# A change to a kernel

A Trainium2 kernel in raw Bass. Each change is traced through the code before it is run; then its result is given, and at the end why.

## The inputs

From the reference program:

~~~python
D_MODEL = 1024
BATCH = 1
SEQ = 1024
DEPTH = 1
HEAD_DIM = 64
NSA_HEADS = 8
NSA_KV = 2
SWA_HEADS = 8
SWA_KV = 2
SWA_WINDOW = 128
NSA_CMP_LEN = 32
NSA_CMP_STRIDE = 16
NSA_CMP_HIDDEN = 4 * HEAD_DIM
NSA_SEL_LEN = 64
NSA_TOP_N = 16
NSA_WINDOW = 512
BLOCK_Q = 128
SEL_Q_BLOCK = 64
D_FF = 4 * D_MODEL
LN_EPS = 1e-5
NEG_INF = -1e30
FORCE_SCORE = 1e9
NSA_Q = NSA_HEADS * HEAD_DIM
NSA_KVW = NSA_KV * HEAD_DIM
SWA_Q = SWA_HEADS * HEAD_DIM
SWA_KVW = SWA_KV * HEAD_DIM
IN_SIZES = (NSA_Q, NSA_KVW, NSA_KVW, NSA_KVW, NSA_KVW, NSA_KVW, NSA_KVW, 3 * NSA_HEADS, SWA_Q, SWA_KVW, SWA_KVW, D_MODEL, D_MODEL)
IN_COLS = sum(IN_SIZES)
kernel_name = "nsa_swa_sink_hybrid_deepnorm"
_drawn_inputs = setup_inputs
def setup_inputs(seed: int = 0) -> dict:
    key = jax.random.key(seed)
    ks = jax.random.split(key, 18)
    beta = (8.0 * DEPTH) ** -0.25
    def nrm(k, shape, scale):
        return jax.random.normal(k, shape, jnp.float32) * scale
    return {
        "x": nrm(ks[0], (BATCH, SEQ, D_MODEL), 1.0),
        "w_in": nrm(ks[1], (DEPTH, D_MODEL, IN_COLS), D_MODEL ** -0.5),
        "cmp_pos_k": nrm(ks[2], (DEPTH, NSA_CMP_LEN, HEAD_DIM), 0.02),
        "cmp_w1_k": nrm(ks[3], (DEPTH, NSA_CMP_LEN, HEAD_DIM, NSA_CMP_HIDDEN), (NSA_CMP_LEN * HEAD_DIM) ** -0.5),
        "cmp_w2_k": nrm(ks[4], (DEPTH, NSA_CMP_HIDDEN, HEAD_DIM), NSA_CMP_HIDDEN ** -0.5),
        "cmp_pos_v": nrm(ks[5], (DEPTH, NSA_CMP_LEN, HEAD_DIM), 0.02),
        "cmp_w1_v": nrm(ks[6], (DEPTH, NSA_CMP_LEN, HEAD_DIM, NSA_CMP_HIDDEN), (NSA_CMP_LEN * HEAD_DIM) ** -0.5),
        "cmp_w2_v": nrm(ks[7], (DEPTH, NSA_CMP_HIDDEN, HEAD_DIM), NSA_CMP_HIDDEN ** -0.5),
        "sink_logits": nrm(ks[8], (DEPTH, SWA_HEADS), 0.5),
        "w_branch_a": nrm(ks[9], (DEPTH, NSA_Q, D_MODEL), beta * NSA_Q ** -0.5),
        "w_branch_b": nrm(ks[10], (DEPTH, SWA_Q, D_MODEL), beta * SWA_Q ** -0.5),
        "w_out": nrm(ks[11], (DEPTH, D_MODEL, D_MODEL), beta * D_MODEL ** -0.5),
        "ln1_g": 1.0 + nrm(ks[12], (DEPTH, D_MODEL), 0.02),
        "ln1_b": nrm(ks[13], (DEPTH, D_MODEL), 0.02),
        "w_up": nrm(ks[14], (DEPTH, D_MODEL, D_FF), D_MODEL ** -0.5),
        "w_down": nrm(ks[15], (DEPTH, D_FF, D_MODEL), beta * D_FF ** -0.5),
        "ln2_g": 1.0 + nrm(ks[16], (DEPTH, D_MODEL), 0.02),
        "ln2_b": nrm(ks[17], (DEPTH, D_MODEL), 0.02),
    }
def setup_inputs(seed=0):
    import zlib
    import numpy as np
    out = dict(_drawn_inputs(seed))
    spreads = {}
    factors = {'cmp_pos_k': 8.0,
     'cmp_w1_k': 8.0,
     'cmp_w2_k': 7.933,
     'cmp_pos_v': 8.0,
     'cmp_w1_v': 3.642,
     'sink_logits': 8.0,
     'ln1_g': 2.774,
     'ln2_g': 8.172,
     'ln2_b': 8.219,
     'ln1_b': 6.667}
    for name, (base, spread) in spreads.items():
        noise = np.random.default_rng([zlib.crc32(name.encode()), seed]).standard_normal(out[name].shape)
        drawn = base * np.exp(spread * noise) if base else spread * noise
        out[name] = __import__('jax').numpy.asarray(drawn.astype(out[name].dtype))
    for name, factor in factors.items():
        out[name] = (out[name] * factor).astype(out[name].dtype)
    return out
~~~

## The kernel

This version passes the check below. Parts that the changes do not touch are left out, as marked.

~~~python
from contextlib import ExitStack
import numpy as np
import concourse.bass as bass
from concourse import mybir
F32 = mybir.dt.float32
F32R = mybir.dt.float32r
ALU = mybir.AluOpType
ACT = mybir.ActivationFunctionType
P = 128
SEQ = 1024
D_MODEL = 1024
HEAD_DIM = 64
HEADS = 8
KV = 2
R = HEADS // KV
CMP_LEN = 32
CMP_STRIDE = 16
CMP_HIDDEN = 4 * HEAD_DIM
SWA_WINDOW = 128
NSA_WINDOW = 512
D_FF = 4 * D_MODEL
LN_EPS = 1e-5
MASKED = 2.0 ** 100
ALPHA = 2.0 ** 0.25
QB = SEQ // P
KT = D_MODEL // P
HALF = 512
CB = 64
CT = CMP_LEN * HEAD_DIM // P
BRANCHES = 3
CHUNK = 2
CHUNKS = D_FF // (CHUNK * P)
KVW = KV * HEAD_DIM
COL_QA = 0
COL_KC = HEADS * HEAD_DIM
COL_VC = COL_KC + KVW
COL_KS = COL_VC + KVW
COL_VS = COL_KS + KVW
COL_KW = COL_VS + KVW
COL_VW = COL_KW + KVW
COL_GA = COL_VW + KVW
COL_QB = COL_GA + BRANCHES * HEADS
COL_KB = COL_QB + HEADS * HEAD_DIM
COL_VB = COL_KB + KVW
COL_GATE_A = COL_VB + KVW
COL_GATE_B = COL_GATE_A + D_MODEL
SLOPES = [2.0 ** (-8.0 * (i + 1) / (2 * HEADS)) for i in range(2 * HEADS)]
GATES = 2 * D_MODEL // P
TURNS = {"swa": 1, "nsa": 3}
PT_RING = 4
EAGER = {"sums": 0.14, "stage_high": -0.22}
HANDOVER = 0.15
GELU_IN = (2.0 / np.pi) ** 0.5
def mixer(u):
    return "swa" if u["kind"] == "swa" else "nsa"
def at_least(engine, sem, count):
    if not (isinstance(count, int) and count <= 0):
        engine.wait_ge(sem, count)
def attention_units():
    units, step, part, seg, block = [], 0, 0, 0, 0
# ... lines 61 to 97 left out
    def cost(kind, u, i):
        if kind in ("scores", "maxima", "exp", "scale"):
            keys = [s["keys"] for s in u["parts"][i]]
            return {"scores": sum(2 * max(0.11, n / 2400) for n in keys), "maxima": sum(0.07 + n / 960 for n in keys),
                    "exp": sum(0.31 + n / 1200 for n in keys), "scale": sum(0.25 + n / 1200 for n in keys)}[kind]
        return {"stage_high": 0.85, "stage_low": 0.85, "sinks": 0.1, "sums": 0.08, "turn": 0.43, "high": 0.5,
                "low": 0.62, "weigh": 0.43, "out_low": 0.5, "out": 0.7, "split_high": 1.0, "split_low": 1.15,
                "branch_high": 1.0, "branch_low": 1.15,
                "gate_piece": 1.3, "gate_out": 1.1}[kind]
# ... lines 107 to 131 left out
        work.update(branch_high=[(None, 0)], branch_low=[(None, 0)])
        ends.update(branch_high=[], branch_low=[])
# ... lines 134 to 149 left out
    orders = {engine: [] for engine in engines}
    while any(len(ends[kind]) < len(work[kind]) for kind in work):
        ready = []
        for engine, kinds in engines.items():
# ... lines 154 to 161 left out
        _, _, engine, kind, n, start = min(ready)
# ... lines 163 to 167 left out
def layer(nc, x, w_in, pos_k, w1_k, w2_k, pos_v, w1_v, w2_v, sinks, w_branch_a, w_branch_b, w_out,
# ... lines 169 to 172 left out
    def sb(name, at, shape, dt=F32):
        return nc.alloc_sbuf_tensor_at(name, shape, dt, offset=base + int(at * kb_))
    def sem(name):
        return ctx.enter_context(nc.semaphore(name))
# ... lines 177 to 196 left out
    xh = sb("xh", 58, [P, KT, SEQ], F32R)
    xl = sb("xl", 90, [P, KT, SEQ], F32R)
# ... lines 199 to 216 left out
    hh = sb("hh", 58, [P, KT, SEQ], F32R)
    hl = sb("hl", 90, [P, KT, SEQ], F32R)
# ... lines 219 to 242 left out
    wd_hi = [sb(f"wd_hi{i}", 186 + 4 * i, [P, D_MODEL], F32R) for i in range(2)]
    x_raw = [sb(f"x_raw{i}", 194 + 4 * i, [P, D_MODEL]) for i in range(2)]
    x_first = x_raw + [sb(f"x_first{i}", 170 + 4 * i, [P, D_MODEL]) for i in range(2)]
    g_in = sb("g_in", 194, [P, 2 * 2 * P])
    g_t = sb("g_t", 196, [P, 2 * 2 * P])
    g_u = sb("g_u", 198, [P, 2 * 2 * P])
    g_out = sb("g_out", 200, [P, 2, 2, KV, CB])
    vT = sb("vT", 194, [P, SEQ])
    gaT = sb("gaT", 198, [P, SEQ])
    wd_lo = [sb(f"wd_lo{i}", 194 + 4 * i, [P, D_MODEL], F32R) for i in range(2)]
    k_hi["cmp"] = sb("k_hi_cmp", 202, [P, KV, CB], F32R)
    k_lo["cmp"] = sb("k_lo_cmp", 202.5, [P, KV, CB], F32R)
    v_hl["cmp"] = sb("v_hl_cmp", 203, [P, 1, KV, 2 * HEAD_DIM], F32R)
    gate = sb("gate", 204, [P, QB, BRANCHES * HEADS])
    wo_raw = sb("wo_raw", 202, [P, D_MODEL])
    gates_dram = nc.dram_tensor("gates", [2, KT, P, SEQ], F32, kind="Internal").ap()
    sums2 = sb("sums2", 202, [P, QB, 2])
    mv2 = sb("mv2", 202.125, [P, QB, 2])
    rstd2 = sb("rstd2", 202.25, [P, QB, 3])
    squares = sb("squares", 203, [P, D_MODEL])
    ps = ctx.enter_context(nc.psum_tensor("ps", [P, 8, HALF], F32))
    def wide(bank):
        return ps[:, bank:bank + 2, :].rearrange("p a b -> p (a b)")
    def score_row(part):
        first, banks = score_bank[part]
        return ps[:, first:first + banks, :].rearrange("p a b -> p (a b)")
    def tiles(bank):
        return ps[:, bank:bank + 2, :].rearrange("p a (b c) -> p (a b) c", c=P)
    SCORE_BANKS = {"swa": (4, 5), "nsa": (0, 1, 2, 3)}
    TURN_BANKS = {"swa": (6,), "nsa": (4, 5, 6)}
    OUT_BANK = 7
    HIDDEN_BANK, SMALL_BANK = 6, 7
    POS_BANK = 3
    H_BANK = (4, 6, 0, 2, 4, 6, 4, 6)
    Y_BANK = ((0, 2), (4, 6))
    const_ready = sem("const_ready")
    window_masks_ready = sem("window_masks_ready")
    masks_ready = sem("masks_ready")
    pool_step = sem("pool_step")
    small_in = sem("small_in")
    sinks_in = sem("sinks_in")
    cmp_w_in = sem("cmp_w_in")
    x_in = [sem(f"x_in{i}") for i in range(4)]
    x_turned = [sem(f"x_turned{i}") for i in range(2)]
    xh_ready = [sem(f"xh_ready{i}") for i in range(2)]
    xl_ready = [sem(f"xl_ready{i}") for i in range(2)]
    w_loaded = [sem(f"w_loaded{i}") for i in range(2)]
    w_hi_ready = [sem(f"w_hi_ready{i}") for i in range(2)]
    w_lo_ready = [sem(f"w_lo_ready{i}") for i in range(2)]
    product_done = [sem(f"product_done{i}") for i in range(2)]
    product_taken = [sem(f"product_taken{i}") for i in range(2)]
    pos_turned = sem("pos_turned")
    pos_ready = sem("pos_ready")
    kc_ready = sem("kc_ready")
    vc_ready = sem("vc_ready")
    cx_ready = sem("cx_ready")
    hidden_done = sem("hidden_done")
    hidden_copied = sem("hidden_copied")
    tanh_done = sem("tanh_done")
    gelu_step = sem("gelu_step")
    gelu_ready = sem("gelu_ready")
    cmp_done = sem("cmp_done")
    cmp_hi_ready = sem("cmp_hi_ready")
    cmp_lo_ready = sem("cmp_lo_ready")
    kv_hi_ready = sem("kv_hi_ready")
    kv_lo_ready = sem("kv_lo_ready")
    v_turned = sem("v_turned")
# ... lines 310 to 355 left out
    z_ready = [sem(f"z_ready{i}") for i in range(2)]
# ... lines 357 to 372 left out
    h_turned = sem("h_turned")
    hh_ready = sem("hh_ready")
    hl_ready = sem("hl_ready")
# ... lines 376 to 387 left out
        before = last_unit_of.get(u["buffer"])
# ... lines 389 to 404 left out
    orders = {m: attention_orders(units, m, q_free, [parts for parts, _ in scores_free],
                                  [u["buffer_free"] for u in units]) for m in SCORE_BANKS}
    SWA_STEPS = sum(u["kind"] == "swa" for u in units)
    SWA_BLOCKS = sum(len(u["blocks"]) for u in units if u["kind"] == "swa")
    SWA_SEGS = sum(len(u["segs"]) for u in units if u["kind"] == "swa")
    def probs(u):
        return {"swa": p_swa[u["step"] % 2], "slc": p_slc, "wc": p_wc}[u["kind"]]
    def slope(u, s):
        return float(SLOPES[(0 if u["kind"] == "swa" else HEADS) + R * u["g"] + s["r"]])
    def turn_bank(u, t):
        return TURN_BANKS[mixer(u)][t % TURNS[mixer(u)]]
    def query_scale(u, r):
        return float(np.float32(-HEAD_DIM ** -0.5 / slope(u, {"r": r})))
    def table(u, s):
        if s["what"] == "cmp":
            return t_cmp[:, u["qb"], :]
        t = {"slc": t_slc, "win": t_win, "swa": t_swa}[s["what"]]
        return t[:, s["table0"]:s["table0"] + s["keys"]]
    def heads_out(u):
        return qb_ if u["kind"] == "swa" else qa
    W_COLS = ([COL_QB, COL_QB + P, COL_KB, COL_VB, COL_QB + 2 * P, COL_QB + 3 * P]
              + [col + j * P for j in range(KT) for col in (COL_GATE_A, COL_GATE_B)]
              + [COL_KC, COL_VC] + [COL_QA + j * P for j in range(4)] + [COL_KS, COL_VS, COL_KW, COL_VW, COL_GA])
    GATE_USE = 3
    NSA_USE = GATE_USE + KT
    UP_USE = ((len(W_COLS) + 1) // 2, len(W_COLS) // 2)
    def wait_taken(engine, slot, uses):
        if GATE_USE < uses <= NSA_USE:
            engine.wait_ge(gate_copied[slot], uses - GATE_USE)
        elif uses > 0:
            engine.wait_ge(product_taken[slot], uses if uses <= GATE_USE else uses - KT)
    SHIFTED_BY_POOL = QB - 1
    def columns(w, col):
        return w[0, :, bass.ds(col, P)].rearrange("(k p) c -> p k c", p=P)
# ... lines 439 to 441 left out
        def load_x(n, slot, tile, loaded, used):
            at_least(sp, used[slot], n)
            sp.dma_start(x_raw[slot][:, :], x[0, bass.ds(tile * P, P), :]).then_inc(loaded[slot], 16)
        def load_w(slot, n, src):
            at_least(sp, w_lo_ready[slot], n)
            sp.dma_start(w_raw[slot][:, :, :], src).then_inc(w_loaded[slot], 16)
        def load_row(slot, n, src):
            at_least(sp, row_lo_ready[slot], n)
            sp.dma_start(row_raw[slot][:, :], src).then_inc(row_loaded[slot], 16)
        def load_block(b):
            load_w(b % 2, b // 2, columns(w_in, W_COLS[b]))
# ... lines 453 to 464 left out
        def store_gates(j):
            for side in range(2):
                sp.wait_ge(gate_copied[side], j + 1)
                sp.dma_start(gates_dram[side, j, :, :], gate_raw[side][:, :]).then_inc(gate_stored[side], 16)
# ... lines 469 to 487 left out
        def load_branches(j):
            slot = j % 2
            for side, w in enumerate((w_branch_a, w_branch_b)):
                sp.dma_start(w_raw[slot][:, 4 * side:4 * side + 4, :], columns(w, j * P)).then_inc(wb_loaded[slot], 16)
        def load_gates(j):
            for side in range(2):
                sp.dma_start(sg[j % 2][:, side, :], gates_dram[side, j, :, :]).then_inc(gates_back[j % 2], 16)
# ... lines 495 to 510 left out
        for slot in range(2):
# ... lines 512 to 522 left out
        for slot in range(CHUNK):
            load_row(slot, 0, w_down[0, slot * P:(slot + 1) * P, :])
        for slot in range(CHUNK):
# ... lines 526 to 534 left out
        for slot in range(CHUNK):
# ... lines 536 to 544 left out
    def _(pool):
# ... lines 546 to 566 left out
        def place_sinks(u):
            at_least(pool, probs_turned, u["buffer_free"])
            keys = u["parts"][0][0]["keys"]
            pool.tensor_copy(probs(u)[:, :, keys], sink_neg[:, R * u["g"]:R * (u["g"] + 1)]).then_inc(sinks_placed, 1)
        def scale_probs(u, part):
            pool.wait_ge(scale_ready, u["part0"] + part + 1)
            for s in u["parts"][part]:
                row = probs(u)[:, s["r"], s["at"]:s["at"] + s["keys"]]
                gate_col = BRANCHES * (R * u["g"] + s["r"]) + {"cmp": 0, "slc": 1, "win": 2, "swa": 0}[s["what"]]
                pool.tensor_scalar(row, row, row_s[mixer(u)][:, u["number"] % 2, s["column"]:s["column"] + 1],
                                   1.0 if u["kind"] == "swa" else gate[:, u["qb"], gate_col:gate_col + 1],
                                   ALU.mult, ALU.mult).then_inc(probs_ready, 1)
# ... lines 579 to 589 left out
        for kind in range(2):
            for g in range(KV):
                seq = kcs[2 * kind + g][:, :].rearrange("p (c t two) -> p two t c", t=CT // 2, two=2)
                for late in range(2):
                    rows = slice(late * CT // 2, (late + 1) * CT // 2)
                    pos = posT[:, kind * CT + late * CT // 2:kind * CT + (late + 1) * CT // 2]
                    pool.tensor_tensor(cx[kind][:, rows, g, 0:CB - 1], seq[:, 0, :, late:late + CB - 1],
                                       pos.unsqueeze(2).to_broadcast([P, CT // 2, CB - 1]),
                                       ALU.add).then_inc(cx_ready, 1)
        pool.wait_ge(product_done[0], UP_USE[0])
        pool.iota(t_slc[:, :], [[-1, SEQ + P]], base=SEQ, channel_multiplier=1,
                  allow_small_or_imprecise_dtypes=True).then_inc(masks_ready, 1)
# ... lines 602 to 617 left out
        def norm_affine(t):
            pool.wait_ge(normed, t + 1)
            pool.tensor_tensor(acc[:, t, :], acc[:, t, :], ln_g[:, :], ALU.mult).then_inc(ln_scaled, 1)
            pool.wait_ge(ln_scaled, t + 1)
            pool.tensor_tensor(acc[:, t, :], acc[:, t, :], ln_b[:, :], ALU.add).then_inc(ln_done, 1)
# ... lines 623 to 638 left out
    def _(act):
        def split_x(n, slot, tile):
            act.wait_ge(x_turned[slot], n + 1)
            act.activation(xh[:, :, bass.ds(tile * P, P)], tiles(4 + 2 * slot), ACT.Copy).then_inc(xh_ready[slot], 1)
        def split_w(slot, n):
            act.wait_ge(w_loaded[slot], (n + 1) * 16)
            at_least(act, product_done[slot], n)
            act.activation(w_hi[slot][:, :, :], w_raw[slot][:, :, :], ACT.Copy).then_inc(w_hi_ready[slot], 1)
# ... lines 647 to 650 left out
        def keys_high(what, slot, n):
            act.wait_ge(product_done[slot], n + 1)
            for g in range(KV):
                rows = slice(g * HEAD_DIM, (g + 1) * HEAD_DIM)
                for to in range(2):
                    act.activation(k_hi[what][to * HEAD_DIM:(to + 1) * HEAD_DIM, g, :], wide(2 * slot)[rows, :],
                                   ACT.Copy).then_inc(kv_hi_ready, 1)
        def values_high(what, i):
            act.wait_ge(v_turned, i + 1)
            for g in range(KV):
                act.activation(v_hl[what][:, :, g, 0:HEAD_DIM], tiles(4)[:, :, g * HEAD_DIM:(g + 1) * HEAD_DIM],
                               ACT.Copy).then_inc(v_hi_ready, 1)
        def product_out(dst, slot, n):
            act.wait_ge(product_done[slot], n + 1)
            act.activation(dst, wide(2 * slot), ACT.Copy).then_inc(product_taken[slot], 1)
        split_w(0, 1)
        product_out(qb_[:, 0, :], 0, 0)
# ... lines 668 to 676 left out
        def stage_queries(u):
            step = u["step"]
            at_least(act, scores_done, q_free[step])
            for r in range(R):
                rows = slice((r % 2) * HEAD_DIM, (r % 2 + 1) * HEAD_DIM)
                act.activation(q_st[mixer(u)][step % 2][rows, r, :],
                               heads_out(u)[rows, 2 * u["g"] + r // 2, u["qb"] * P:(u["qb"] + 1) * P],
                               ACT.Copy, scale=query_scale(u, r)).then_inc(q_hi_ready, 1)
        def exps(u, part):
            p, m = probs(u), mixer(u)
            for s in u["parts"][part]:
                n = u["number"] % 2
                c = s["column"]
                act.wait_ge(row_max, s["number"] + 1)
                if u["kind"] == "swa":
                    act.wait_ge(sinks_placed, u["step"] + 1)
                row = p[:, s["r"], s["at"]:s["at"] + s["keys"] + (u["kind"] == "swa")]
                act.activation(row, row, ACT.Exp, scale=-1.0, bias=m_neg[m][:, n, c:c + 1],
                               accum_out=row_l[m][:, n, c:c + 1]).then_inc(exp_done, 1)
        def turned_high(u, i):
            t, m = u["block0"] + i, mixer(u)
            rows = CB if u["blocks"][i][0] == "cmp" else P
            act.wait_ge(probs_turned, t + 1)
            at_least(act, values_done, t - PT_RING + 1)
            act.activation(pt_hi[m][t % PT_RING][0:rows, :, :],
                           ps[0:rows, turn_bank(u, t), :].rearrange("p (r q) -> p r q", r=R),
                           ACT.Copy).then_inc(pt_hi_ready, 1)
        def outputs_low(u):
            act.wait_ge(values_done, u["block0"] + len(u["blocks"]))
            at_least(act, o_ready, 2 * u["step"])
            act.activation(o_sum[mixer(u)][0:HEAD_DIM, :, :],
                           ps[HEAD_DIM:P, OUT_BANK, :].rearrange("p (r q) -> p r q", r=R),
                           ACT.Copy).then_inc(o_low_ready, 1)
        def branch_high(slot, i):
            act.wait_ge(wb_loaded[slot], i * 32 + 32)
            at_least(act, y_done[0], i * 2 + (slot - 1) if not isinstance(i, int) or i else 0)
            act.activation(w_hi[slot][:, :, :], w_raw[slot][:, :, :], ACT.Copy).then_inc(wb_hi_ready[slot], 1)
        def gate_out(b):
            side, j = b % 2, b // 2
            act.wait_ge(product_done[side], GATE_USE + j + 1)
            at_least(act, gate_stored[side], 16 * j)
            act.activation(gate_raw[side][:, :], wide(2 * side), ACT.Copy).then_inc(gate_copied[side], 1)
        def attention(m):
            for n, (what, u, i) in enumerate(orders[m]["act"]):
# ... lines 721 to 739 left out
        act.wait_ge(o_ready, 2 * SWA_STEPS)
        act.wait_ge(product_done[0], NSA_USE + 1)
        for g in range(KV):
            rows = slice(g * HEAD_DIM, (g + 1) * HEAD_DIM)
            act.activation(kcs[g][0:HEAD_DIM, :], wide(0)[rows, :], ACT.Copy).then_inc(kc_ready, 1)
            act.activation(kcs[g][HEAD_DIM:P, 0:SEQ - 1], wide(0)[rows, 1:SEQ],
                           ACT.Copy).then_inc(kc_ready if g == 0 else product_taken[0], 1)
        split_w(1, NSA_USE + 1)
        for i in range(2):
# ... lines 749 to 751 left out
        act.wait_ge(hidden_done, 1)
        act.activation(g_in[:, :], ps[:, HIDDEN_BANK, :], ACT.Copy).then_inc(hidden_copied, 1)
        act.wait_ge(gelu_step, 3)
        act.activation(g_u[:, :], g_t[:, :], ACT.Tanh, scale=float(GELU_IN)).then_inc(tanh_done, 1)
# ... lines 756 to 770 left out
        product_out(vT[:, :], 1, NSA_USE + 4)
        act.wait_ge(product_done[1], UP_USE[1])
        branch_high(1, 0)
        product_out(gaT[:, :], 0, NSA_USE + 5)
        values_high("win", 2)
        act.wait_ge(product_done[0], UP_USE[0])
        attention("nsa")
        def merge(i, more):
            for slot in range(2):
                act.wait_ge(gates_back[slot], i * 32 + 32)
                act.activation(sg[slot][:, :, :], sg[slot][:, :, :], ACT.Sigmoid).then_inc(sg_ready[slot], 1)
                act.wait_ge(wo_loaded, i * 32 + 16 * (slot + 1))
                act.activation(wo_hi[:, i * 2 + slot, :], wo_raw[:, :], ACT.Copy).then_inc(wo_hi_ready, 1)
                if more:
                    branch_high(slot, i + 1)
        act.wait_ge(o_ready, 2 * STEPS)
        act.wait_ge(values_done, BLOCKS)
        for half in range(2):
# ... lines 789 to 794 left out
        def stage_merged(slot, n, tile):
            at_least(act, mix_done[slot], n)
            act.activation(mst_hi[slot][:, :, :], merged[:, :, bass.ds(tile * P, P)],
                           ACT.Copy).then_inc(mst_hi_ready[slot], 1)
        def deviation(slot, count):
            act.wait_ge(var_ready, count + 1)
            act.activation(rstd[:, slot, 0:1], mv[:, slot, 1:2], ACT.Sqrt, bias=eps[:, :]).then_inc(std_ready, 1)
        act.wait_ge(y_done[1], KT)
        act.wait_ge(merged_ready, KT - 1)
        for slot in range(2):
# ... lines 805 to 807 left out
        for slot in range(2):
# ... lines 809 to 816 left out
        for slot in range(2):
# ... lines 818 to 820 left out
        for t in range(QB):
            act.wait_ge(h_turned, t + 1)
            act.activation(hh[:, :, t * P:(t + 1) * P], tiles(H_BANK[t]), ACT.Copy).then_inc(hh_ready, 1)
        def relu_out(slot, c):
            act.wait_ge(product_done[slot], c + (UP_USE[slot] + 1))
            at_least(act, usq_ready[slot], c)
            act.activation(relu[slot][:, :], wide(2 * slot), ACT.Relu).then_inc(relu_ready[slot], 1)
        def hidden_high(slot, c, parity):
            act.wait_ge(usq_ready[slot], c + 1)
            at_least(act, down_done, (c - 1) * 16)
            act.activation(uh[parity][:, slot, :], usq[slot][:, :], ACT.Copy).then_inc(uh_ready[slot], 1)
        def down_weights(c):
            for slot in range(CHUNK):
                act.wait_ge(row_loaded[slot], (c + 1) * 16)
                at_least(act, down_done, c * 16)
                act.activation(wd_hi[slot][:, :], row_raw[slot][:, :], ACT.Copy).then_inc(row_hi_ready[slot], 1)
        def mlp_step(c, parity, ups, splits):
            down_weights(c)
            if ups:
                for slot in range(CHUNK):
                    if splits:
                        split_w(slot, c + (UP_USE[slot] + 2))
                    relu_out(slot, c + 1)
                for slot in range(CHUNK):
                    hidden_high(slot, c + 1, 1 - parity)
        for slot in range(CHUNK):
            split_w(slot, UP_USE[slot] + 1)
            relu_out(slot, 0)
        for slot in range(CHUNK):
# ... lines 850 to 856 left out
        for slot in range(CHUNK):
            act.wait_ge(row_loaded[slot], CHUNKS * 16)
            act.wait_ge(product_done[slot], UP_USE[slot] + CHUNKS)
            act.activation(wd_last_hi[slot][:, :], row_raw[slot][:, :], ACT.Copy).then_inc(row_hi_ready[slot], 1)
        def deviation2(t):
            act.wait_ge(mean2_ready, t + 1)
            act.activation(squares[:, :], acc[:, t, :], ACT.Square, bias=mv2[:, t, 0:1],
                           accum_out=mv2[:, t, 1:2]).then_inc(var2_ready, 1)
            act.wait_ge(var2_ready, t + 1)
            act.activation(rstd2[:, t, 0:1], mv2[:, t, 1:2], ACT.Sqrt, scale=1.0 / D_MODEL,
                           bias=eps[:, :]).then_inc(std2_ready, 1)
        def normalise2(t):
            act.wait_ge(shift_ready, t + 1)
            act.activation(acc[:, t, :], acc[:, t, :], ACT.Identity, scale=rstd2[:, t, 1:2],
                           bias=rstd2[:, t, 2:3]).then_inc(normed2, 1)
# ... lines 872 to 877 left out
    def _(dve):
        def split_x(n, slot, tile):
            dve.wait_ge(xh_ready[slot], n + 1)
            cols = bass.ds(tile * P, P)
            dve.tensor_tensor(xl[:, :, cols], tiles(4 + 2 * slot), xh[:, :, cols],
                              ALU.subtract).then_inc(xl_ready[slot], 1)
        def split_w(slot, n):
            dve.wait_ge(w_hi_ready[slot], n + 1)
            dve.tensor_tensor(w_lo[slot][:, :, :], w_raw[slot][:, :, :], w_hi[slot][:, :, :],
                              ALU.subtract).then_inc(w_lo_ready[slot], 1)
# ... lines 888 to 891 left out
        dve.wait_ge(pos_turned, 1)
        dve.tensor_copy(posT[:, :], ps[:, POS_BANK, 0:2 * CT]).then_inc(pos_ready, 1)
        def keys_low(what, slot, number):
            dve.wait_ge(kv_hi_ready, 4 * number + 4)
            for g in range(KV):
                rows = slice(g * HEAD_DIM, (g + 1) * HEAD_DIM)
                for to in range(2):
                    last = dve.tensor_tensor(k_lo[what][to * HEAD_DIM:(to + 1) * HEAD_DIM, g, :], wide(2 * slot)[rows, :],
                                             k_hi[what][rows, g, :], ALU.subtract)
                    last.then_inc(product_taken[slot] if g and to else kv_lo_ready, 1)
        def values_low(what, number):
            dve.wait_ge(v_hi_ready, 2 * number + 2)
            for g in range(KV):
                dve.tensor_tensor(v_hl[what][:, :, g, HEAD_DIM:P], tiles(4)[:, :, g * HEAD_DIM:(g + 1) * HEAD_DIM],
                                  v_hl[what][:, :, g, 0:HEAD_DIM], ALU.subtract).then_inc(v_lo_ready, 1)
        def product_out(dst, slot, n):
            dve.wait_ge(product_done[slot], n + 1)
            dve.tensor_copy(dst, wide(2 * slot)).then_inc(product_taken[slot], 1)
        split_w(0, 1)
        dve.wait_ge(sinks_in, 16)
# ... lines 912 to 922 left out
        def stage_queries(u):
            step = u["step"]
            for r in range(R):
                rows = slice((r % 2) * HEAD_DIM, (r % 2 + 1) * HEAD_DIM)
                other = slice((1 - r % 2) * HEAD_DIM, (2 - r % 2) * HEAD_DIM)
                dve.wait_ge(q_hi_ready, R * step + r + 1)
                dve.scalar_tensor_tensor(
                    out=q_st[mixer(u)][step % 2][other, r, :],
                    in0=heads_out(u)[rows, 2 * u["g"] + r // 2, u["qb"] * P:(u["qb"] + 1) * P],
                    scalar=query_scale(u, r), in1=q_st[mixer(u)][step % 2][rows, r, :],
                    op0=ALU.mult, op1=ALU.subtract).then_inc(q_lo_ready, 1)
        def maxima(u, part):
            p = probs(u)
            at_least(dve, probs_turned, u["buffer_free"])
            dve.wait_ge(scores_done, u["part0"] + part + 1)
            row = score_row(u["part0"] + part)
            for s in u["parts"][part]:
                c, h = s["column"], R * u["g"] + s["r"]
                start = sink_neg[:, h:h + 1] if u["kind"] == "swa" else 3e38
                dve.tensor_tensor_reduce(out=p[:, s["r"], s["at"]:s["at"] + s["keys"]],
                                         in0=row[:, s["score0"]:s["score0"] + s["keys"]],
                                         in1=table(u, s), scale=slope(u, s), scalar=start, op0=ALU.add, op1=ALU.min,
                                         accum_out=m_neg[mixer(u)][:, u["number"] % 2, c:c + 1]).then_inc(row_max, 1)
        def one_over_sums(u, part):
            n, segs = u["number"] % 2, u["parts"][part]
            dve.wait_ge(exp_done, segs[-1]["number"] + 1)
            cols = slice(segs[0]["column"], segs[-1]["column"] + 1)
            dve.reciprocal(row_s[mixer(u)][:, n, cols], row_l[mixer(u)][:, n, cols]).then_inc(scale_ready, 1)
        def turned_low(u, i):
            t = u["block0"] + i
            rows = CB if u["blocks"][i][0] == "cmp" else P
            dve.wait_ge(pt_hi_ready, t + 1)
            dve.tensor_tensor(pt_lo[mixer(u)][t % PT_RING][0:rows, :, :], ps[0:rows, turn_bank(u, t), :].rearrange("p (r q) -> p r q", r=R),
                              pt_hi[mixer(u)][t % PT_RING][0:rows, :, :], ALU.subtract).then_inc(pt_lo_ready, 1)
        def outputs(u):
            dve.wait_ge(o_low_ready, u["step"] + 1)
            both = ps[0:HEAD_DIM, OUT_BANK, :].rearrange("p (a b q) -> p b a q", b=2, q=P)
            low = o_sum[mixer(u)][0:HEAD_DIM, :, :].rearrange("p (a b) q -> p b a q", b=2)
            for odd in range(2):
                dve.tensor_tensor(heads_out(u)[odd * HEAD_DIM:(odd + 1) * HEAD_DIM, 2 * u["g"]:2 * u["g"] + 2,
                                               u["qb"] * P:(u["qb"] + 1) * P],
                                  both[:, odd], low[:, odd], ALU.add).then_inc(o_ready, 1)
        def branch_low(slot, i):
            dve.wait_ge(wb_hi_ready[slot], i + 1)
            dve.tensor_tensor(w_lo[slot][:, :, :], w_raw[slot][:, :, :], w_hi[slot][:, :, :],
                              ALU.subtract).then_inc(wb_lo_ready[slot], 1)
# ... lines 969 to 992 left out
        split_w(0, NSA_USE + 1)
        dve.wait_ge(product_done[1], NSA_USE + 1)
        for g in range(KV):
            rows = slice(g * HEAD_DIM, (g + 1) * HEAD_DIM)
            dve.tensor_copy(kcs[KV + g][0:HEAD_DIM, :], wide(2)[rows, :]).then_inc(vc_ready, 1)
            dve.tensor_copy(kcs[KV + g][HEAD_DIM:P, 0:SEQ - 1],
                            wide(2)[rows, 1:SEQ]).then_inc(vc_ready if g == 0 else product_taken[1], 1)
        split_w(1, NSA_USE + 1)
        for i in range(2):
# ... lines 1002 to 1033 left out
        def merged_heads_low():
            for slot in range(2):
                dve.wait_ge(mst_head_hi, slot + 1)
                dve.tensor_tensor(mst_lo[slot][:, 0:KT - 1, :], merged[:, 0:KT - 1, slot * P:(slot + 1) * P],
                                  mst_hi[slot][:, 0:KT - 1, :], ALU.subtract).then_inc(mst_head_lo, 1)
# ... lines 1039 to 1052 left out
        for half in range(2):
            dve.wait_ge(oa_hi_ready, half + 1)
            rows = slice(2 * half, 2 * half + 2)
            dve.tensor_tensor(oal[:, rows, :], qa[:, rows, :], oah[:, rows, :], ALU.subtract).then_inc(oa_lo_ready, 1)
# ... lines 1057 to 1059 left out
        merge(KT // 2 - 1, False)
        def split_row(slot, n, lo, hi):
            dve.wait_ge(row_hi_ready[slot], n + 1)
            dve.tensor_tensor(lo, row_raw[slot][:, :], hi, ALU.subtract).then_inc(row_lo_ready[slot], 1)
        def stage_merged(slot, n, tile):
            dve.wait_ge(mst_hi_ready[slot], n + 1)
            dve.tensor_tensor(mst_lo[slot][:, :, :], merged[:, :, bass.ds(tile * P, P)], mst_hi[slot][:, :, :],
                              ALU.subtract).then_inc(mst_lo_ready[slot], 1)
        STEPS_OF_NORM = 3
        def norm(t, slot, count):
            for half in range(2):
                dve.bn_stats(bn[:, slot, half, :], acc[:, t, half * HALF:(half + 1) * HALF]).then_inc(ln_step, 1)
            dve.wait_ge(ln_step, count * STEPS_OF_NORM + 2)
            dve.bn_aggr(mv[:, slot, :], bn[:, slot, :, :].rearrange("p a b -> p (a b)")).then_inc(var_ready, 1)
            dve.wait_ge(std_ready, count + 1)
            dve.reciprocal(rstd[:, slot, 1:2], rstd[:, slot, 0:1]).then_inc(ln_step, 1)
            dve.wait_ge(ln_step, count * STEPS_OF_NORM + 3)
            dve.tensor_scalar(acc[:, t, :], acc[:, t, :], mv[:, slot, 0:1], rstd[:, slot, 1:2],
                              ALU.subtract, ALU.mult).then_inc(normed, 1)
        def add_residual(slot, n, t):
            dve.wait_ge(xres_in[slot], (n + 1) * 16)
            dve.wait_ge(mix_done[slot], n + 1)
            dve.scalar_tensor_tensor(out=acc[:, t, :], in0=x_raw[slot][:, :], scalar=ALPHA, in1=wide(2 * slot),
                                     op0=ALU.mult, op1=ALU.add).then_inc(z_ready[slot], 1)
            dve.wait_ge(z_ready[slot], n + 1)
        dve.wait_ge(gated[1], KT)
        dve.tensor_tensor(merged[:, KT - 1, :], sg[1][:, 0, :], sg[1][:, 1, :], ALU.add).then_inc(merged_ready, 1)
        for slot in range(2):
# ... lines 1088 to 1096 left out
        for slot in range(2):
# ... lines 1098 to 1100 left out
        for t in range(QB):
            dve.wait_ge(hh_ready, t + 1)
            dve.tensor_tensor(hl[:, :, t * P:(t + 1) * P], tiles(H_BANK[t]), hh[:, :, t * P:(t + 1) * P],
                              ALU.subtract).then_inc(hl_ready, 1)
        def hidden_low(slot, c, parity):
            dve.wait_ge(uh_ready[slot], c + 1)
            dve.tensor_tensor(ul[parity][:, slot, :], usq[slot][:, :], uh[parity][:, slot, :],
                              ALU.subtract).then_inc(ul_ready[slot], 1)
        def add_down(c, q):
            dve.wait_ge(down_done, c * 16 + (q + 1))
            cols = acc[:, q // 2, (q % 2) * HALF:(q % 2 + 1) * HALF]
            dve.tensor_tensor(cols, cols, ps[:, 4 + q % 4, :], ALU.add).then_inc(down_added, 1)
        def mlp_step(c, parity, ups, splits):
            for slot in range(CHUNK):
# ... lines 1115 to 1127 left out
        for slot in range(CHUNK):
            dve.sem_inc(ul_ready[slot], 1)
        for slot in range(CHUNK):
            split_w(slot, UP_USE[slot] + 1)
        for slot in range(CHUNK):
# ... lines 1133 to 1138 left out
        def add_last(q):
            dve.wait_ge(down_done, (CHUNKS - 1) * 16 + (q + 1))
            cols = acc[:, q // 2, (q % 2) * HALF:(q % 2 + 1) * HALF]
            dve.tensor_tensor_reduce(out=cols, in0=ps[:, 4 + q % 4, :], in1=cols, scale=1.0, scalar=0.0,
                                     op0=ALU.add, op1=ALU.add,
                                     accum_out=sums2[:, q // 2, q % 2:q % 2 + 1]).then_inc(down_added, 1)
        def minus_mean(t):
            dve.wait_ge(down_added, 16 * (CHUNKS - 1) + 2 * t + 2)
            dve.tensor_scalar(mv2[:, t, 0:1], sums2[:, t, 0:1], sums2[:, t, 1:2], -1.0 / D_MODEL,
                              ALU.add, ALU.mult).then_inc(mean2_ready, 1)
        def scale_and_shift(t):
            dve.wait_ge(std2_ready, t + 1)
            dve.reciprocal(rstd2[:, t, 1:2], rstd2[:, t, 0:1]).then_inc(rstd2_step, 1)
            dve.wait_ge(rstd2_step, t + 1)
            dve.tensor_scalar(rstd2[:, t, 2:3], mv2[:, t, 0:1], rstd2[:, t, 1:2], 1.0,
                              ALU.mult, ALU.mult).then_inc(shift_ready, 1)
        def scale_rows(t):
            dve.wait_ge(normed2, t + 1)
            dve.tensor_tensor(acc[:, t, :], acc[:, t, :], ln_g[:, :], ALU.mult).then_inc(scaled2, 1)
        def shift_rows(t):
            dve.wait_ge(scaled2, t + 1)
            dve.tensor_tensor(acc[:, t, :], acc[:, t, :], ln_b[:, :], ALU.add).then_inc(late_out_ready, 1)
        dve.wait_ge(ln_in, 64)
        for t in range(QB):
            add_last(2 * t)
            add_last(2 * t + 1)
            if t >= 1:
                scale_and_shift(t - 1)
            minus_mean(t)
            if t >= 2:
                scale_rows(t - 2)
        scale_and_shift(QB - 1)
        scale_rows(QB - 2)
        scale_rows(QB - 1)
        shift_rows(QB - 1)
    @block.tensor
    def _(pe):
        def turn_x(t):
            pe.wait_ge(x_in[t % 4], 16 * (t // 4 + 1))
            at_least(pe, xl_ready[t % 2], t // 2)
            for k in range(KT):
                last = pe.transpose(tiles(4 + 2 * (t % 2))[:, k, :], x_first[t % 4][:, k * P:(k + 1) * P], ident[:, :])
            last.then_inc(x_turned[t % 2], 1)
        def product_piece(slot, n, k, hi, lo, taken):
            if k == 0:
                pe.wait_ge(w_lo_ready[slot], n + 1)
                if taken:
                    wait_taken(pe, slot, taken)
            for p, (w, a) in enumerate(((w_hi, hi), (w_hi, lo), (w_lo, hi))):
                for half in range(2):
                    last = pe.matmul(ps[:, 2 * slot + half, :], w[slot][:, k, :],
                                     a[:, k, half * HALF:(half + 1) * HALF],
                                     start=(k == 0 and p == 0), stop=(k == KT - 1 and p == 2))
            if k == KT - 1:
                last.then_inc(product_done[slot], 1)
        def half_product(slot, half, tiles_of_k, hi, lo):
            for k in tiles_of_k:
                for p, (w, a) in enumerate(((w_hi, hi), (w_hi, lo), (w_lo, hi))):
                    last = pe.matmul(ps[:, 2 * slot + half, :], w[slot][:, k, :], a[:, k, half * HALF:(half + 1) * HALF],
                                     start=(k == 0 and p == 0), stop=(k == KT - 1 and p == 2))
            return last
        def product(slot, n, hi, lo, taken):
            for k in range(KT):
                product_piece(slot, n, k, hi, lo, taken)
        def project(slot, n):
            product(slot, n, xh, xl, n)
        pe.wait_ge(const_ready, 1)
        for t in range(4):
            turn_x(t)
        pe.wait_ge(small_in, 32)
        pe.transpose(ps[:, POS_BANK, 0:2 * CT], pos_nat[:, :], ident[0:2 * CT, 0:2 * CT]).then_inc(pos_turned, 1)
        for slot in range(2):
            pe.wait_ge(xl_ready[slot], 2)
        for slot in range(2):
            pe.wait_ge(w_lo_ready[slot], 1)
            for part in range(2):
                turn_x(4 + 2 * slot + part)
                half_product(slot, 0, range(part * KT // 2, (part + 1) * KT // 2), xh, xl)
        for slot in range(2):
            pe.wait_ge(xl_ready[slot], QB // 2)
        pe.wait_ge(pos_ready, 1)
        for slot in range(2):
            half_product(slot, 1, range(KT), xh, xl).then_inc(product_done[slot], 1)
        project(0, 1)
        project(1, 1)
        project(0, 2)
        def turn_values(src, number, slot, n):
            wait_taken(pe, slot, n + 1)
            at_least(pe, v_lo_ready, 2 * number)
            for k in range(QB):
                last = pe.transpose(tiles(4)[:, k, :], src[:, k * P:(k + 1) * P], ident[:, :])
            last.then_inc(v_turned, 1)
        turn_values(vT, 0, 1, 1)
        project(1, 2)
        def in_banks(start, count):
            edges = [start] + [e for e in (HALF, 2 * HALF) if start < e < start + count] + [start + count]
            return [(a - start, b - a) for a, b in zip(edges, edges[1:])]
        def scores(u, part):
            number = u["part0"] + part
            row = score_row(number)
            pe.wait_ge(q_lo_ready, R * (u["step"] + 1))
            at_least(pe, row_max, scores_free[number][1])
            for s in u["parts"][part]:
                for c, n in in_banks(s["score0"], s["keys"]):
                    for k in (k_hi, k_lo):
                        last = pe.matmul(row[:, s["score0"] + c:s["score0"] + c + n],
                                         q_st[mixer(u)][u["step"] % 2][:, s["r"], :],
                                         k[s["what"]][:, u["g"], s["key0"] + c:s["key0"] + c + n],
                                         start=(k is k_hi), stop=(k is k_lo))
            last.then_inc(scores_done, 1)
        def turn_probs(u, i):
            t = u["block0"] + i
            what, _, at = u["blocks"][i]
            rows = CB if what == "cmp" else P
            pe.wait_ge(probs_ready, u["seg0"] + len(u["segs"]))
            if t == SWA_BLOCKS:
# ... lines 1255 to 1257 left out
            for r in range(R):
                last = pe.transpose(ps[0:rows, turn_bank(u, t), r * P:(r + 1) * P], probs(u)[:, r, at:at + rows],
                                    ident[:, :])
            last.then_inc(probs_turned, 1)
        def weigh_values(u, i):
            t = u["block0"] + i
            what, kb, _ = u["blocks"][i]
            rows = CB if what == "cmp" else P
            pe.wait_ge(pt_lo_ready, t + 1)
            first = u["first_of_step"] and i == 0
# ... lines 1268 to 1270 left out
            for n, pt in enumerate((pt_hi, pt_lo)):
                last = pe.matmul(ps[:, OUT_BANK, :], v_hl[what][0:rows, kb, u["g"], :],
                                 pt[mixer(u)][t % PT_RING][0:rows, :, :].rearrange("p r q -> p (r q)"),
                                 start=(first and n == 0), stop=(last_block and n == 1))
            last.then_inc(values_done, 1)
        def attention(m):
            for what, u, i in orders[m]["pe"]:
                if what == "scores":
                    scores(u, i)
                elif what == "turn":
                    turn_probs(u, i)
                elif what == "weigh":
                    weigh_values(u, i)
                else:
                    b, k = divmod(i, KT)
                    n = GATE_USE + b // 2
                    product_piece(b % 2, n, k, xh, xl, n)
# ... lines 1288 to 1299 left out
        for kind in range(2):
            for f in range(2):
                col = (2 * kind + f) * P
                for t in range(CT):
                    last = pe.matmul(ps[:, HIDDEN_BANK, col:col + P], cw1[kind][:, t, f * P:(f + 1) * P],
                                     cx[kind][:, t, :, :].rearrange("p g c -> p (g c)"),
                                     start=(t == 0), stop=(t == CT - 1))
        last.then_inc(hidden_done, 1)
        project(0, NSA_USE + 3)
        pe.wait_ge(gelu_ready, 1)
# ... lines 1310 to 1312 left out
        for g in range(KV):
            for f in range(2):
                last = pe.matmul(ps[0:CB, SMALL_BANK, P + g * HEAD_DIM:P + (g + 1) * HEAD_DIM],
                                 g_out[:, 1, f, g, :], cw2v[:, f, :], start=(f == 0), stop=(f == 1))
        last.then_inc(cmp_done, 1)
        project(1, NSA_USE + 3)
        project(0, NSA_USE + 4)
# ... lines 1320 to 1326 left out
        for slot in range(2):
# ... lines 1328 to 1334 left out
        def merge(i):
            for slot in range(2):
                pe.wait_ge(wb_lo_ready[slot], i + 1)
                at_least(pe, gated[slot], i * 2)
                for side, hi, lo in ((1, obh, obl), (0, oah, oal)):
                    if side == 0 and slot == 0:
                        pe.wait_ge(oa_lo_ready, 2)
                    for k in range(4):
                        for p, (w, a) in enumerate(((w_hi, hi), (w_hi, lo), (w_lo, hi))):
                            for half in range(2):
                                last = pe.matmul(ps[:, Y_BANK[slot][side] + half, :], w[slot][:, 4 * side + k, :],
                                                 a[:, k, half * HALF:(half + 1) * HALF],
                                                 start=(k == 0 and p == 0), stop=(k == 3 and p == 2))
                    last.then_inc(y_done[side], 1)
        merge(0)
        with pe.Fori(1, KT // 2) as i:
            merge(i)
        def mix(n, slot, head_first=False):
            if head_first:
                pe.wait_ge(mst_head_lo, slot + 1)
            else:
                pe.wait_ge(mst_lo_ready[slot], n + 1)
            at_least(pe, z_ready[slot], n)
            for k in range(KT):
                if head_first and k == KT - 1:
                    pe.wait_ge(mst_lo_ready[slot], 1)
                for p, (a, w) in enumerate(((mst_hi, wo_hi), (mst_hi, wo_lo), (mst_lo, wo_hi))):
                    for half in range(2):
                        last = pe.matmul(ps[:, 2 * slot + half, :], a[slot][:, k, :],
                                         w[:, k, half * HALF:(half + 1) * HALF],
                                         start=(k == 0 and p == 0), stop=(k == KT - 1 and p == 2))
            last.then_inc(mix_done[slot], 1)
        pe.wait_ge(gated[0], KT)
        pe.wait_ge(wo_lo_ready, KT)
        mix(0, 0, True)
        mix(0, 1, True)
        with pe.Fori(1, QB // 2) as i:
            for slot in range(2):
                mix(i, slot)
        def turn_h(t):
            pe.wait_ge(ln_done, t + 1)
            if t >= 4:
                pe.wait_ge(hl_ready, t - 3 if t < 6 else t - 1)
            elif t >= 2:
                pe.wait_ge(z_ready[t - 2], QB // 2)
            for k in range(KT):
                last = pe.transpose(tiles(H_BANK[t])[:, k, :], acc[:, t, k * P:(k + 1) * P], ident[:, :])
            last.then_inc(h_turned, 1)
        for t in range(QB - 2):
            turn_h(t)
        def up(c):
            for slot in range(CHUNK):
                at_least(pe, relu_ready[slot], c)
                product(slot, c + UP_USE[slot], hh, hl, 0)
        def down(c, parity, wd_hi=wd_hi, wd_lo=wd_lo):
            for slot in range(CHUNK):
                pe.wait_ge(row_lo_ready[slot], c + 1)
                pe.wait_ge(ul_ready[slot], c + 2)
            for q in range(16):
                if q >= 4:
                    pe.wait_ge(down_added, c * 16 + (q - 3))
                else:
                    at_least(pe, down_added, c * 16 + (q - 3) if not isinstance(c, int) or c else 0)
                tile, half = q // 2, q % 2
                for f in range(CHUNK):
                    for p, (a, w) in enumerate(((uh, wd_hi), (uh, wd_lo), (ul, wd_hi))):
                        last = pe.matmul(ps[:, 4 + q % 4, :], a[parity][:, f, tile * P:(tile + 1) * P],
                                         w[f][:, half * HALF:(half + 1) * HALF],
                                         start=(f == 0 and p == 0), stop=(f == CHUNK - 1 and p == 2))
                last.then_inc(down_done, 1)
        pe.wait_ge(hl_ready, QB // 2)
        for slot in range(2):
            pe.wait_ge(w_lo_ready[slot], UP_USE[slot] + 1)
            half_product(slot, 0, range(KT), hh, hl)
            turn_h(QB - 2 + slot)
        pe.wait_ge(hl_ready, QB)
        for slot in range(2):
            half_product(slot, 1, range(KT), hh, hl).then_inc(product_done[slot], 1)
        up(1)
        down(0, 0)
        up(2)
        down(1, 1)
        with pe.Fori(1, CHUNKS // 2 - 1) as i:
            up(i * 2 + 1)
            down(i * 2, 0)
            up(i * 2 + 2)
            down(i * 2 + 1, 1)
        up(CHUNKS - 1)
        down(CHUNKS - 2, 0)
        down(CHUNKS - 1, 1, wd_last_hi, wd_last_lo)
    ctx.close()
_INS = ["x", "w_in", "cmp_pos_k", "cmp_w1_k", "cmp_w2_k", "cmp_pos_v", "cmp_w1_v", "cmp_w2_v", "sink_logits",
        "w_branch_a", "w_branch_b", "w_out", "ln1_g", "ln1_b", "w_up", "w_down", "ln2_g", "ln2_b"]
def kernel(**inputs):
    import concourse.bacc as bacc
    from concourse.bass_utils import run_bass_kernel_spmd
    nc = bacc.Bacc("TRN2", target_bir_lowering=False, num_devices=1)
    arrays = {f"in_{name}": np.ascontiguousarray(inputs[name]) for name in _INS}
    args = [nc.dram_tensor(name, a.shape, mybir.dt.from_np(a.dtype), kind="ExternalInput").ap()
            for name, a in arrays.items()]
    args.append(nc.dram_tensor("out_h", (1, SEQ, D_MODEL), F32, kind="ExternalOutput").ap())
    layer(nc, *args)
    return run_bass_kernel_spmd(nc, [arrays], core_ids=[0]).results[0]["out_h"]
~~~

## The check

Each version is built for the chip and then run in the instruction-level simulator with its race detector on. The run must end, and the outputs must be finite and agree with the reference within bounds. A version can fail by a data race, a semaphore race, a deadlock, NaN or inf, wrong values, a read of memory that it has not written, or a refusal by the build. The simulator fills memory that was never written with NaN and refuses most reads of bytes that still belong to an earlier tile.

## Change 1, to the kernel above

~~~diff
--- before.py
+++ after.py
@@ -1191,10 +1191,10 @@
                                      start=(k == 0 and p == 0), stop=(k == KT - 1 and p == 2))
             if k == KT - 1:
                 last.then_inc(product_done[slot], 1)
-        def half_product(slot, half, tiles_of_k, hi, lo):
+        def part_product(slot, tokens, tiles_of_k, hi, lo):
             for k in tiles_of_k:
                 for p, (w, a) in enumerate(((w_hi, hi), (w_hi, lo), (w_lo, hi))):
-                    last = pe.matmul(ps[:, 2 * slot + half, :], w[slot][:, k, :], a[:, k, half * HALF:(half + 1) * HALF],
+                    last = pe.matmul(wide(2 * slot)[:, tokens], w[slot][:, k, :], a[:, k, tokens],
                                      start=(k == 0 and p == 0), stop=(k == KT - 1 and p == 2))
             return last
         def product(slot, n, hi, lo, taken):
@@ -1213,12 +1213,12 @@
             pe.wait_ge(w_lo_ready[slot], 1)
             for part in range(2):
                 turn_x(4 + 2 * slot + part)
-                half_product(slot, 0, range(part * KT // 2, (part + 1) * KT // 2), xh, xl)
+                part_product(slot, slice(0, HALF), range(part * KT // 2, (part + 1) * KT // 2), xh, xl)
         for slot in range(2):
             pe.wait_ge(xl_ready[slot], QB // 2)
         pe.wait_ge(pos_ready, 1)
         for slot in range(2):
-            half_product(slot, 1, range(KT), xh, xl).then_inc(product_done[slot], 1)
+            part_product(slot, slice(HALF, SEQ), range(KT), xh, xl).then_inc(product_done[slot], 1)
         project(0, 1)
         project(1, 1)
         project(0, 2)
@@ -1402,14 +1402,15 @@
                                          w[f][:, half * HALF:(half + 1) * HALF],
                                          start=(f == 0 and p == 0), stop=(f == CHUNK - 1 and p == 2))
                 last.then_inc(down_done, 1)
-        pe.wait_ge(hl_ready, QB // 2)
         for slot in range(2):
             pe.wait_ge(w_lo_ready[slot], UP_USE[slot] + 1)
-            half_product(slot, 0, range(KT), hh, hl)
-            turn_h(QB - 2 + slot)
-        pe.wait_ge(hl_ready, QB)
-        for slot in range(2):
-            half_product(slot, 1, range(KT), hh, hl).then_inc(product_done[slot], 1)
+        for turned, quarter, slot in ((2, 0, 0), (4, 1, 0), (4, 0, 1), (4, 1, 1), (6, 2, 0), (6, 2, 1), (8, 3, 0), (8, 3, 1)):
+            pe.wait_ge(hl_ready, turned)
+            last = part_product(slot, slice(quarter * 2 * P, (quarter + 1) * 2 * P), range(KT), hh, hl)
+            if quarter == 3:
+                last.then_inc(product_done[slot], 1)
+            if (quarter, slot) in ((1, 0), (1, 1)):
+                turn_h(QB - 2 + slot)
         up(1)
         down(0, 0)
         up(2)
~~~

### Trace

1. The diff, in order.
 - Hunk 1: `half_product(slot, half, ...)` becomes `part_product(slot, tokens, ...)`. The output is now `wide(2 * slot)[:, tokens]` and the moving operand is `a[:, k, tokens]`. Banks 2*slot and 2*slot+1.
 - Hunk 2: the two calls in the first projection pass `slice(0, HALF)` and `slice(HALF, SEQ)`.
 - Hunk 3: the first `up` product is cut into four 256-token quarters per slot, each behind `pe.wait_ge(hl_ready, turned)`. The waits for `hl_ready` 4 and 8 ahead of the halves go. Both `w_lo_ready` waits move to the front. `turn_h(6)` and `turn_h(7)` follow quarter 1 of slots 0 and 1. Touched: banks 0 to 3 (products), 4 to 7 (turns), `hl_ready`, `product_done`.

2. Hunk 1, address check. `wide(bank)` is `ps[:, bank:bank + 2, :]` flattened to 1024 columns.
 - `tokens = slice(0, 512)` gives bank 2*slot, columns 0..511; `slice(512, 1024)` gives bank 2*slot+1. These are the old addresses.
 - A quarter q covers flat columns 256q..256q+255: quarters 0 and 1 are the two halves of bank 2*slot, quarters 2 and 3 those of the next bank.
 - Each matmul writes 256 fp32 = 1 KiB inside one 2 KiB bank, so none crosses a bank. The operands remain SBUF F32R tiles and the output PSUM, which TensorE may write.

3. Hunk 2, the first projection. In the loop over `part`, the calls take k 0..3 and then 4..7 with `slice(0, HALF)`; `start` is at k = 0, p = 0 and `stop` at k = 7, p = 2. The second call carries the `product_done` increment on its returned last matmul. Same instructions as before, so nothing moves here.

4. Hunk 3, accumulation. Does the `start` of quarter 1 damage quarter 0 in the same bank? The Trainium skill's PSUM page states that the first-matmul flag clears the written bits of the whole bank on the quadrants written, but leaves the data. Quarter 0 of slot 0 runs k 0..7 to its `stop` before quarter 1 starts, and matmuls on this engine complete in program order. No further accumulation returns to quarter 0, so its sums stay. The same holds for quarters 2 and 3.

5. Hunk 3, inputs. Quarter 0 reads `hh` and `hl` tokens 0..255, tiles 0 and 1.
 - DVE writes `hl[:, :, t * P:(t + 1) * P]` after `dve.wait_ge(hh_ready, t + 1)` and then increments `hl_ready`. So `hl_ready` >= 2 covers both arrays for tiles 0 and 1.
 - Quarter 1 with 4 covers tiles 2 and 3; quarter 2 with 6 covers tiles 4 and 5; quarter 3 with 8 covers tiles 6 and 7. The read side is in step.

6. Hunk 3, outputs. What did banks 0 to 3 hold? `H_BANK = (4, 6, 0, 2, 4, 6, 4, 6)`.
 - `turn_h(2)` transposes into `tiles(0)`, that is banks 0 and 1, all 1024 columns.
 - `turn_h(3)` fills banks 2 and 3.
 - These are read by ACT, `act.activation(hh[:, :, t * P:(t + 1) * P], tiles(H_BANK[t]), ACT.Copy)`, and after it by DVE, `dve.tensor_tensor(hl[...], tiles(H_BANK[t]), hh[...], ALU.subtract)`.
 - The last reader of banks 0 and 1 is therefore DVE at t = 2, whose increment takes `hl_ready` to 3. For banks 2 and 3 it is t = 3, taking it to 4.

7. The loop by hand against that.
 - Trip 1, (2, 0, 0): waits `hl_ready` >= 2, then writes bank 0 columns 0..255. It needs 3 for bank 0 to be free.
 - Trip 2, (4, 1, 0): waits 4; bank 0 is free by then.
 - Trip 3, (4, 0, 1) writes bank 2 after 4: covered exactly.
 - Middle trip, (6, 2, 0): bank 1 after 6, fine. Last trip, (8, 3, 1): bank 3 after 8, with `product_done[1]` incremented once.
 Only the first trip falls short. The removed `pe.wait_ge(hl_ready, QB // 2)` was the wait for 4 that covered it.

8. Does any earlier PE wait supply the missing 3? The preceding PE instructions are `for t in range(QB - 2): turn_h(t)`.
 - In `turn_h`, t = 4 waits `t - 3` = 1 and t = 5 waits 2. t = 2 and 3 wait for `z_ready`. No value of 3 is reached.
 - `ln_done` >= 6 comes from Pool's `norm_affine`, which waits for `normed` and `ln_scaled`, nothing about the turned tile 2.

9. Do the `w_lo_ready[slot]` waits at UP_USE[slot] + 1 imply it? The DVE lines that split this first up weight are left out. In the passing code, however, the PE reaches that wait before it issues `turn_h(6)`, and `turn_h(7)` for slot 1. The printed DVE loop over QB has just the wait and the subtract as its body, and it needs both turns to finish. A DVE split placed after that loop would have hung the passing version, and the next printed `split_w(slot, UP_USE[slot] + 1)` is the following use. So on DVE this split precedes the loop and says nothing about tile 2.

10. The collision. After `hl_ready` reaches 2, DVE has still to wait for `hh_ready` 3 and to read banks 0 and 1 for tile 2. PE may by then be through `turn_h(5)` and its next instruction is a matmul with `start` into bank 0. Nothing orders this write after the DVE read at t = 2. The ACT read at t = 2 is not ordered before it by `hl_ready` >= 2 either. The PSUM page warns that two engines in one bank and quadrant at once raise a collision, without a stall.

11. Remaining places.
 - `turn_h(6)` waits `hl_ready` 5, so tile 4 has left banks 4 and 5; `turn_h(7)` waits 6 for banks 6 and 7. Tiles 4 and 5 were turned earlier.
 - `hl_ready` 8 comes after both turns in PE order. No cycle appears.
 - `product_done[slot]` receives one increment per slot, as before.

12. Weighing. Accumulation flags, shapes, counts and progress all hold. The one fault is the first quarter's write to bank 0 behind a wait of 2 where the readers of tile 2 finish at 3. The missing ordering is there on every schedule; stale or overwritten values in `hh` and `hl` would only be its consequence. The forecast is a data race between the PE's matmul into bank 0 and the ACT or DVE reads of tile 2.

Verdict before the run: it fails with a data race (chance of passing: 4 in 100).

### Result

The version failed with a data race.

~~~text
PsumBankConflict: PSUM bank conflict (core 0): PE WRITE(ps) and the earlier Activation READ(ps) both use PSUM bank 0, partitions 0-31, and nothing orders them: the earlier instruction is Activation instruction #736 and engine PE is only synchronized with Activation instructions through #735.
Prior Instruction I-2840 : ACT Activation wait:S[h_turned]>=3 out=[dt.float32r@hh_116_set+256:[[8192, 128], [1024, 8], [1, 128]]] in=[dt.float32@ps_set:[[4096, 128], [1, 1024]], 0, 1, 0] func=ActivationFunctionType.Copy  update:S[hh_ready]++1
Current Instruction I-10485 :  PE Matmult wait:S[hl_ready]>=2 out=[dt.float32@ps_set:[[4096, 128], [1, 256]]] in=[dt.float32r@hh_116_set:[[8192, 128], [1, 256]], dt.float32r@w_hi0_68_set:[[1024, 128], [1, 128]]] start_tensor_calc=True stop_tensor_calc=False tile_size=(128, 128) tile_position=(0, 0) 
~~~

## Trying a fix

Steps 6, 7 and 10 found this fault: PE Matmult `I-10485` waits only for `hl_ready` >= 2, while Activation `I-2840`, the tile 2 copy behind `h_turned` >= 3, reads bank 0. Only the first tuple falls short; the patch must supply 3, after both tile 2 readers.

~~~diff
--- before.py
+++ after.py
@@ -1405,5 +1405,5 @@
         for slot in range(2):
             pe.wait_ge(w_lo_ready[slot], UP_USE[slot] + 1)
-        for turned, quarter, slot in ((2, 0, 0), (4, 1, 0), (4, 0, 1), (4, 1, 1), (6, 2, 0), (6, 2, 1), (8, 3, 0), (8, 3, 1)):
+        for turned, quarter, slot in ((3, 0, 0), (4, 1, 0), (4, 0, 1), (4, 1, 1), (6, 2, 0), (6, 2, 1), (8, 3, 0), (8, 3, 1)):
             pe.wait_ge(hl_ready, turned)
             last = part_product(slot, slice(quarter * 2 * P, (quarter + 1) * 2 * P), range(KT), hh, hl)
~~~

DVE raises `hl_ready` to 3 only after its tile 2 subtract, which itself waits for `hh_ready` 3 from the ACT copy, so both readers precede the matmul. `turn_h(2)` is already issued, so the wait can end. Banks 2 and 3 stay behind 4. The remaining risk is the second `w_lo_ready` wait, now at the front: the left-out split of slot 1 is likely before the turning loop, which makes a deadlock unlikely. Chance of passing: 94 in 100.

The patched version passed the check.

The pass confirms that a wait for 3 orders the bank 0 write after both tile 2 readers, and that the second `w_lo_ready` wait at the front causes no deadlock, which the forecast could only call likely because those lines are left out. The patch cures the fault; the patched version was not run on a chip. It gives up part of the early start: quarter 0's inputs are ready at 2, yet it waits for tile 2 as well.

## Why change 1 failed

The deciding rule comes from the message and the Trainium skill's PSUM page: two engines in one bank and quadrant must be ordered. Before the change, `pe.wait_ge(hl_ready, QB // 2)` made PE wait for 4, which covered the inputs and the last readers of banks 0 to 3.

A chip would be harmed where the accesses overlap: that page says a collision raises an error and colliding reads mostly return wrong data (not run).

The trace in hindsight. The forecast was right. Steps 6 and 7 decided it, and step 8's search for another wait holds. Step 9 rested on left-out DVE lines, inferring where the first up weight is split from the order in the passing kernel. The message settles that doubt for ACT's read, since the `w_lo_ready` waits did not order PE after it. The trace named the ACT or the DVE read; the message names ACT's, and a conflict with DVE's read is likely but was not shown. No second fault was named, and the pass of the patched version showed none.

To carry over. When a product is split so that it starts on fewer ready inputs, check that the lowered wait count, or another wait, still covers the last reader of the PSUM bank it writes, since the old, larger count may have guarded both.
